# A change to a kernel

A Trainium2 kernel in Tile for eight cores. Each change is traced through the code before it is run; then its result is given, and at the end why.

## The inputs

From the reference program:

~~~python
D_MODEL = 1024
BATCH = 1
SEQ = 256
DEPTH = 1
N_ATTN_HEADS = 8
ATTN_HEAD_DIM = 64
ATTN_WIDTH = N_ATTN_HEADS * ATTN_HEAD_DIM
MOBA_BLOCK = 256
MOBA_TOPK = 3
Q_BLOCK = 128
GMLP_GROUPS = 8
GMLP_GROUP_DIM = 64
GMLP_WIDTH = GMLP_GROUPS * GMLP_GROUP_DIM
GMLP_CHUNK = 128
IN_SPLITS = (ATTN_WIDTH, 2 * ATTN_WIDTH, 3 * ATTN_WIDTH,
             3 * ATTN_WIDTH + GMLP_WIDTH, 3 * ATTN_WIDTH + 2 * GMLP_WIDTH,
             3 * ATTN_WIDTH + 2 * GMLP_WIDTH + D_MODEL)
IN_COLS = 3 * ATTN_WIDTH + 2 * GMLP_WIDTH + 2 * D_MODEL
PEER_HEADS = 8
PEER_N_KEYS = 128
PEER_N_EXPERTS = PEER_N_KEYS * PEER_N_KEYS
PEER_QUERY_DIM = 256
PEER_HALF = PEER_QUERY_DIM // 2
PEER_TOPK = 16
PEER_TOKEN_BLOCK = 128
ALPHA = float((2.0 * DEPTH) ** 0.25)
BETA = float((8.0 * DEPTH) ** -0.25)
LN_EPS = 1e-5
kernel_name = 'moba_gmlp_peer_deepnorm_adaln_block'
_drawn_inputs = setup_float32
def setup_float32(seed: int = 0) -> dict:
    key = jax.random.key(0)
    ks = jax.random.split(key, 24)
    L, D = DEPTH, D_MODEL
    nrm = lambda k, shape, s: jax.random.normal(k, shape, jnp.float32) * s
    return {
        'x': nrm(ks[0], (BATCH, SEQ, D), 1.0),
        'c': nrm(ks[1], (BATCH, D), 1.0),
        'w_cond': nrm(ks[2], (L, D, 6 * D), 0.2 * D ** -0.5),
        'b_cond': nrm(ks[3], (L, 6 * D), 0.01),
        'w_in': nrm(ks[4], (L, D, IN_COLS), D ** -0.5),
        'w_attn_up': nrm(ks[5], (L, ATTN_WIDTH, D), ATTN_WIDTH ** -0.5),
        'w_gmlp_up': nrm(ks[6], (L, GMLP_WIDTH, D), GMLP_WIDTH ** -0.5),
        'w_out': nrm(ks[7], (L, D, D), BETA * D ** -0.5),
        'sgu_ln_g': 1.0 + nrm(ks[8], (L, GMLP_GROUPS, GMLP_GROUP_DIM), 0.02),
        'sgu_ln_b': nrm(ks[9], (L, GMLP_GROUPS, GMLP_GROUP_DIM), 0.02),
        'w_spatial': nrm(ks[10], (L, GMLP_GROUPS, GMLP_CHUNK, GMLP_CHUNK), 0.5 * GMLP_CHUNK ** -0.5),
        'b_spatial': 1.0 + nrm(ks[11], (L, GMLP_GROUPS, GMLP_CHUNK), 0.02),
        'ln1_g': 1.0 + nrm(ks[12], (L, D), 0.02),
        'ln1_b': nrm(ks[13], (L, D), 0.02),
        'w_peer_q': nrm(ks[14], (L, D, PEER_HEADS * PEER_QUERY_DIM), D ** -0.5),
        'peer_sub_keys': nrm(ks[15], (L, PEER_HEADS, 2, PEER_N_KEYS, PEER_HALF), PEER_HALF ** -0.5),
        'peer_u': nrm(ks[16], (L, PEER_N_EXPERTS, D), D ** -0.5),
        'peer_v': nrm(ks[17], (L, PEER_N_EXPERTS, D), BETA),
        'ln2_g': 1.0 + nrm(ks[18], (L, D), 0.02),
        'ln2_b': nrm(ks[19], (L, D), 0.02),
    }
def setup_float32(seed=0):
    import zlib
    import numpy as np
    out = dict(_drawn_inputs(seed))
    spreads = {}
    factors = {'sgu_ln_g': 15.884,
     'sgu_ln_b': 17.181,
     'b_spatial': 3.417,
     'ln2_g': 24.55,
     'ln2_b': 23.992}
    for name, (base, spread) in spreads.items():
        noise = np.random.default_rng([zlib.crc32(name.encode()), seed]).standard_normal(out[name].shape)
        drawn = base * np.exp(spread * noise) if base else spread * noise
        out[name] = __import__('jax').numpy.asarray(drawn.astype(out[name].dtype))
    for name, factor in factors.items():
        out[name] = (out[name] * factor).astype(out[name].dtype)
    return out
def setup_inputs():
    return {k: jnp.asarray(v).astype(jnp.bfloat16) for k, v in setup_float32(0).items()}
~~~

## The kernel

This version passes the check below. Parts that the changes do not touch are left out, as marked.

~~~python
import ml_dtypes
import numpy as np
from concourse import mybir, bass
AX = ("core_a", "core_b", "hbm")
RG = [list(range(8))]
BF = mybir.dt.bfloat16
H = mybir.dt.float16
F32 = mybir.dt.float32
I32 = mybir.dt.int32
ALU = mybir.AluOpType
ACT = mybir.ActivationFunctionType
X_AXIS = mybir.AxisListType.X
ALPHA = float(2.0 ** 0.25)
# ... lines 14 to 31 left out
def _bias():
    q = np.arange(128)
    bias = np.full((8, 128, 384), -1e30, np.float32)
# ... lines 35 to 60 left out
def kernel(tc, ins, outs):
    nc = tc.nc
    V, S, G, T, Y = nc.vector, nc.scalar, nc.gpsimd, nc.tensor, nc.sync
# ... lines 64 to 67 left out
    cf_t = nc.inline_tensor(cf_np, name="const_f")
    SYNC = mybir.DependencyInfo(mybir.DependencyClass.Sync, mybir.DependencyReason.DATA)
    def after(inst, other):
        tc.add_manual_dep(inst.ins, other.ins.name, SYNC, reason="issue order of bulk loads")
        return inst
    from contextlib import ExitStack
    with ExitStack() as es:
# ... lines 75 to 78 left out
        PSW = es.enter_context(tc.psum_pool(name="psw", bufs=1))
        PSU = es.enter_context(tc.psum_pool(name="psu", bufs=2))
        PSB = es.enter_context(tc.psum_pool(name="psb", bufs=3))
        def sb(name, shape, dt, tag=None):
            return P1.tile(shape, dt, name=name, tag=tag or name)
        def ps(name, shape, dt=F32):
            return PSA.tile(shape, dt, name=name, tag="psa")
        def psu(name, shape, dt=F32):
            return PSU.tile(shape, dt, name=name, tag="psu")
        def psb(name, shape, dt=F32):
            return PSB.tile(shape, dt, name=name, tag="psb")
# ... lines 90 to 100 left out
        gs = [sb("gs0", [128, 8, 16, 16], H)]
        gr = [sb(f"gr{h}", [128, 8, 16, 16], H) for h in range(2)]
# ... lines 103 to 108 left out
        S.dma_start(out=cT[:], in_=ins["c"][0].unsqueeze(1))
        x_sb = sb("x_sb", [128, 2, 1024], BF, "xw0")
        xd = ins["x"][0]
        Y.dma_start(out=x_sb[:, 0, :], in_=xd[0:128, :])
        Y.dma_start(out=x_sb[:, 1, :], in_=xd[128:256, :])
        wc = sb("wc", [128, 6144], BF, "big")
        S.dma_start(out=wc[:, 0:2048], in_=ins["w_cond"][0][:, 0:2048])
        identb = sb("identb", [128, 128], BF)
        Y.dma_start(out=identb[:], in_=id_t[:, :])
        vrow = sb("vrow", [64, 128], BF)
        Y.dma_start(out=vrow[0:48, :], in_=ins["b_cond"][0].rearrange("(a p) -> a p", p=128))
        Y.dma_start(out=vrow[48:56, :], in_=ins["ln1_g"][0].rearrange("(a p) -> a p", p=128))
        Y.dma_start(out=vrow[56:64, :], in_=ins["ln1_b"][0].rearrange("(a p) -> a p", p=128))
        pid = Y.partition_id()
        wsrc = sb("wsrc", [128, 512], H)
        V.memset(wsrc[:], 0.0)
        onesb = sb("onesb", [1, 64], BF)
        G.memset(onesb[:], 1.0)
        negh = sb("negh", [128, 2], F32)
        G.memset(negh[:], -0.5)
        epst = sb("epst", [128, 1], F32)
        G.memset(epst[:], EPS)
        onesm = sb("onesm", [128, 128], BF)
        G.memset(onesm[:], 1.0 / 1024)
        ones1 = sb("ones1", [128, 128], BF)
        G.memset(ones1[:], 1.0)
        scr = sb("scr", [128, 1], F32)
        def rsqrt(o, v, n):
            V.tensor_scalar(o, v, EPS, None, op0=ALU.add)
            G.tensor_tensor(o, o, negh[:, 0:n], op=ALU.pow)
# ... lines 139 to 141 left out
        def xchg(dst, src, **kw):
            k = nx[0]
            nx[0] += 1
            inc = cc.remote_dma_broadcast_einops(dst, src, remote_sem=sem[k], **kw)
            cc.wait_inc(sem[k], inc, acquire=[dst])
        es.enter_context(tc.manual_schedule(engines={mybir.EngineType.PE, mybir.EngineType.DVE, mybir.EngineType.Activation, mybir.EngineType.Pool, mybir.EngineType.SP}))
        S.activation(scr[:], epst[:], ACT.Gelu)
        cth = sb("cth", [128, 1], F32)
        S.activation(cth[:], cT[:], ACT.Tanh, scale=0.5)
        cs = sb("cs", [128, 1], H)
        pwm = PSW.tile([128, 512], F32, name="pwm")
# ... lines 153 to 158 stand in the diff
        vg = sb("vg", [128, 16], F32)
        win = ins["w_in"][0].rearrange("(k p) c -> p k c", p=128)
        wqk = sb("wqk", [128, 8, 128], BF, "wqkd")
        wgu = sb("wgu", [128, 8, 64], BF)
        wvg = sb("wvg", [128, 8, 128], BF, "wvg_sE")
        wga = sb("wga", [128, 8, 128], BF, "wga_gt2r")
        wgg = sb("wgg", [128, 8, 128], BF, "wgg_x1z")
        Y.dma_start(out=wvg[:, :, 0:64], in_=win[:, :, bass.ds(pid * 64 + 1024, 64)])
        Y.dma_start(out=wvg[:, :, 64:128], in_=win[:, :, bass.ds(pid * 64 + 2048, 64)])
        xn = sb("xn", [128, 2, 1024], H, "xw1")
# ... lines 169 to 171 left out
        def xstats(i):
            for j in range(2):
                V.bn_stats(st[:, i, j, :], x_sb[:, i, 512 * j:512 * j + 512])
        def xaggr(i):
            V.bn_aggr(mv[:, i, :], st[:, i].rearrange("p a b -> p (a b)"))
            rsqrt(rs[:, i:i + 1], mv[:, i, 1:2], 1)
        def xnorm(i):
            V.tensor_scalar(xn[:, i, :], x_sb[:, i, :], mv[:, i, 0:1], rs[:, i:i + 1], op0=ALU.subtract, op1=ALU.mult)
        identh = sb("identh", [128, 128], H)
        xstats(0)
        nb = sb("nb", [128, 1], F32)
        V.scalar_tensor_tensor(cs[:], cth[:], 1.0, cT[:], op0=ALU.add, op1=ALU.mult)
        xaggr(0)
        G.tensor_scalar(nb[:], mv[:, 0, 0:1], rs[:, 0:1], -1.0, op0=ALU.mult, op1=ALU.mult)
        S.activation(xn[:, 0, :], x_sb[:, 0, :], ACT.Identity, scale=rs[:, 0:1], bias=nb[:])
        xstats(1)
        V.bn_aggr(mv[:, 1, :], st[:, 1].rearrange("p a b -> p (a b)"))
        V.tensor_scalar(vt8[:], vt_ps[:, 0:48], 0.125, None, op0=ALU.mult)
        rsqrt(rs[:, 1:2], mv[:, 1, 1:2], 1)
        V.tensor_scalar(vt8[:, 8:24], vt8[:, 8:24], 0.125, None, op0=ALU.add)
        V.tensor_scalar(vt8[:, 32:48], vt8[:, 32:48], 0.125, None, op0=ALU.add)
        pm1 = psu("pm1", [128, 16])
        for j in range(16):
            pm1_mm = T.matmul(pm1[:, j:j + 1], wc[:, 128 * j:128 * j + 128], cs[:], start=True, stop=True)
        warm(1)
        mp1 = V.scalar_tensor_tensor(modp1[:], pm1[:], 0.5, vt8[:, 0:16], op0=ALU.mult, op1=ALU.add)
        xchg(modr1[:], modp1[:], repeat="R p f -> S p R f")
        V.tensor_copy(identh[:], identb[:])
        V.tensor_copy(vg[:], vt_ps[:, 48:64])
        xnorm(1)
        after(Y.dma_start(out=wqk[:, :, 0:64], in_=win[:, :, bass.ds(pid * 64, 64)]), pm1_mm)
        Y.dma_start(out=wqk[:, :, 64:128], in_=win[:, :, bass.ds(pid * 64 + 512, 64)])
        wsp = sb("wsp", [128, 128], BF)
        Y.dma_start(out=wsp[:], in_=ins["w_spatial"][0, 0])
        bias = sb("bias", [128, 384], BF)
        Y.dma_start(out=bias[:], in_=bias_t[bass.ds(pid, 1), :, :].rearrange("a p f -> p (a f)"))
        Y.dma_start(out=wgu[:], in_=win[:, :, bass.ds(pid * 64 + 1536, 64)])
        bsp = sb("bsp", [1, 128], BF)
        sgb = sb("sgb", [128, 2, 64], BF)
        Y.dma_start(out=bsp[:], in_=ins["b_spatial"][0])
        Y.dma_start(out=sgb[:, 0, :], in_=ins["sgu_ln_g"][0].broadcast_to([128, 64]))
        Y.dma_start(out=sgb[:, 1, :], in_=ins["sgu_ln_b"][0].broadcast_to([128, 64]))
        Y.dma_start(out=wga[:], in_=win[:, :, bass.ds(pid * 128 + 2560, 128)])
        Y.dma_start(out=wgg[:], in_=win[:, :, bass.ds(pid * 128 + 3584, 128)])
        wup = sb("wup", [128, 8, 128], BF, "wup_s2")
        Y.dma_start(out=wup[0:64], in_=ins["w_attn_up"][0].rearrange("(r p) c -> p r c", p=64))
        Y.dma_start(out=wup[64:128], in_=ins["w_gmlp_up"][0].rearrange("(r p) c -> p r c", p=64))
        xo = sb("xo", [32, 1024], BF)
# ... lines 220 to 231 stand in the diff
        V.tensor_reduce(ms1[:], modr1[:].rearrange("p r c -> p c r"), axis=X_AXIS, op=ALU.add)
# ... lines 233 to 244 stand in the diff
        for n, k in enumerate(KO):
            T.matmul(pqk[:], wqk[:, k, :], hT[:, k, :], start=(n == 0), stop=(n == 7))
        def zmm(po, w, ks=range(8)):
            for k in ks:
                T.matmul(po, w[:, k, :], hT[:, k, :], start=(k == 0), stop=(k == 7))
        pS = [psb(f"pS{i}", [128, 256]) for i in range(2)]
        QT = ((0, 128), (128, 256))
        for i, (o, n) in enumerate(QT):
            T.matmul(pS[i][:, 0:n], identb[:], bias[:, o:o + n], start=True, stop=False)
        pwt = psu("pwt", [128, 128], BF)
        T.transpose(pwt[:], wspm[:], identb[:])
        pgu = psu("pgu", [128, 256])
        zmm(pgu[64:128, :], wgu, range(3))
# ... lines 258 to 267 stand in the diff
        vsb = sb("vsb", [128, 2, 64], H)
        wspT = sb("wspT", [128, 128], BF)
        pr_ = sb("pr_", [128, 384], F32)
# ... lines 271 to 292 stand in the diff
        S.activation(guT[64:128, :], pgu[64:128, :], ACT.Gelu)
        def soft(i):
            o, n = QT[i]
            V.reciprocal(sm[:, i:i + 1], sm[:, i:i + 1])
            V.tensor_scalar(prb[:, o:o + n], pr_[:, o:o + n], sm[:, i:i + 1], None, op0=ALU.mult)
            for b in range(n // 128):
                j = o // 128 + b
# ... lines 300 to 321 stand in the diff
        pat = ps("pat", [64, 256])
        T.matmul(pat[:, 0:128], vsb[:, 0, :], ptb[:, 0, :], start=True, stop=True)
        T.matmul(pat[:, 128:256], vsb[:, 0, :], ptb[:, 1, :], start=True, stop=False)
        T.matmul(pat[:, 128:256], vsb[:, 1, :], ptb[:, 2, :], start=False, stop=True)
        V.tensor_tensor(cat[64:128, :], psv[64:128, :], guT[64:128, :], op=ALU.mult)
        xchg(catr[64:128], cat[64:128, :], repeat="R p f -> S p R f")
        cat_s = S.copy(cat[0:64, :], pat[:])
# ... lines 329 to 338 stand in the diff
            return Y.dma_start(out=urs[il][:], in_=ins["peer_u"][0][128 * il:128 * il + 128, :])
        zmm(pgate2[:], wgg)
        S.activation(sg[:, 0, :], pgate[:], ACT.Tanh, scale=0.5)
# ... lines 342 to 348 stand in the diff
            r = V.scalar_tensor_tensor(modp2[g][:], pm2[:], 0.5, vt8[:, 16 + 16 * g:32 + 16 * g], op0=ALU.mult, op1=ALU.add)
            xchg(modr2[g][:], modp2[g][:], repeat="R p f -> S p R f")
# ... lines 351 to 357 stand in the diff
            return m
        g1m = mat("g1m", vg[:, 0:8])
        b1m = mat("b1m", vg[:, 8:16])
        x1z = sb("x1z", [128, 8, 2, 16, 4], H, "wgg_x1z")
        G.memset(x1z[:], 0.0)
        pxo = psu("pxo", [128, 8, 32], BF)
        for k in range(8):
            T.transpose(pxo[:, k, :], xo[:, 128 * k:128 * k + 128], identb[0:32, 0:32])
        xoT = sb("xoT", [128, 8, 32], H)
        S.activation(xoT[:], pxo[:], ACT.Copy, scale=ALPHA)
        S.activation(scr[:], epst[:], ACT.Sqrt)
        warm(2)
        pG = psb("pG", [128, 256])
        pA = psb("pA", [128, 256])
        for r in range(8):
            T.matmul(pG[:], wup[64:128, r, :], catr[64:128, r, :], start=(r == 0), stop=(r == 7))
        for r in range(8):
            T.matmul(pA[:], wup[0:64, r, :], catr[0:64, r, :], start=(r == 0), stop=(r == 7))
        m1 = sb("m1", [128, 256], H)
        m2 = sb("m2", [128, 256], H)
        V.scalar_tensor_tensor(m2[:], sg[:, 1, :], 1.0, pG[:], op0=ALU.add, op1=ALU.mult)
        V.scalar_tensor_tensor(m1[:], sg[:, 0, :], 1.0, pA[:], op0=ALU.add, op1=ALU.mult)
        V.tensor_tensor(mrg[:], m1[:], m2[:], op=ALU.add)
        po = gs[0][:].rearrange("p s a b -> p s (a b)").rearrange("p s (k t) -> p s k t", k=8)
        por = gr[1][:].rearrange("p s a b -> p s (a b)").rearrange("p s (k t) -> p s k t", k=8)
        for q in range(4):
            pop = (psb if q % 2 == 0 else ps)("pop", [128, 2, 256])
            for j in range(2):
                T.matmul(pop[:, j, :], wout[:, 256 * q + 128 * j:256 * q + 128 * j + 128], mrg[:], start=True, stop=True)
            o, i = po[:, :, 2 * q:2 * q + 2, :], pop[:].rearrange("p k (s t) -> p s k t", s=8)
# ... lines 388 to 405 stand in the diff
        def u_tr(il):
            pts[il] = psu("upt", [128, 8, 128], BF)
            for k in range(8):
                T.transpose(pts[il][:, k, :], urs[il][:, 128 * k:128 * k + 128], identb[:])
        def u_ev(il, E):
            if E == "V":
# ... lines 412 to 421 stand in the diff
                T.matmul(pO[g][:], identh[:], por[:, r, 4 * g:4 * g + 4, :], start=(r == 0), stop=(r == 7))
        def bc(v, n=8):
            return v.unsqueeze(2).broadcast_to([128, n, 32])
        def bcm(v):
            return v.unsqueeze(1).broadcast_to([128, 8, 32])
        def ln_T(nm, y, o, g, b, parts, after_mm):
            sq = sb(nm + "_sq", [128, 8, 32], BF)
            pst = ps(nm + "_st", [128, 32])
            pse = ps(nm + "_se", [128, 32])
            for lo, hi in parts():
                V.tensor_tensor(sq[:, lo:hi], y[:, lo:hi], y[:, lo:hi], op=ALU.mult)
                for k in range(lo, hi):
                    T.matmul(pst[:], onesm[:], y[:, k, :], start=(k == 0), stop=(k == 7))
                for k in range(lo, hi):
                    T.matmul(pse[:], onesm[:], sq[:, k, :], start=(k == 0), stop=(k == 7))
# ... lines 437 to 445 left out
            V.tensor_tensor(t[:, hv[0]], y[:, hv[0]], bcm(muh[:])[:, hv[0]], op=ALU.subtract)
            V.tensor_tensor(va[:], pse[:], mu2[:], op=ALU.subtract)
            S.activation(va[:], va[:], ACT.Sqrt, bias=epst[:])
            V.tensor_tensor(t[:, hv[1]], y[:, hv[1]], bcm(muh[:])[:, hv[1]], op=ALU.subtract)
            for s_ in hv:
                V.tensor_tensor(t[:, s_], t[:, s_], g[:, s_], op=ALU.mult)
            with nc.allow_low_precision(reason="the scale multiplies f16 data"):
                V.reciprocal(rd[:], va[:])
            for s_ in hv:
                V.tensor_tensor(t[:, s_], t[:, s_], bcm(rd[:])[:, s_], op=ALU.mult)
            return [V.tensor_tensor(o[:, s_], t[:, s_], b[:, s_], op=ALU.add) for s_ in hv]
        yf = sb("yf", [128, 8, 32], H)
        yy = sb("yy", [128, 8, 32], H)
        def y1_parts():
            for g in range(2):
                sl = slice(4 * g, 4 * g + 4)
                V.tensor_tensor(yf[:, sl], pO[g][:], bc(gt1h[:, sl], 4), op=ALU.mult)
# ... lines 463 to 514 stand in the diff
            Y.dma_start(out=g2b2[:, j, :], in_=ins[nm][0].rearrange("(c d) -> c d", c=4).unsqueeze(0).broadcast_to([16, 4, 256]))
        for il in range(12, 16):
            u_load(il)
        vw = sb("vw", [128, 16, 1024], BF, "wv")
        vq = [(d, q) for d in range(2) for q in range(4)]
        def v_load(n, gate=None):
            for _ in range(n):
                d, q = vq.pop(0)
                x = Y.dma_start(out=vw[:, 4 * q:4 * q + 4, 512 * d:512 * d + 512],
                                in_=ins["peer_v"][0][512 * q:512 * q + 512, 512 * d:512 * d + 512].rearrange("(a p) d -> p a d", p=128))
# ... lines 525 to 530 stand in the diff
        G.tensor_copy(cdi[:], cf[:, 580:580 + NC].unsqueeze(1).broadcast_to([128, 2, NC]))
        aidx = sb("aidx", [128, 16, 16], H)
        G.tensor_copy(aidx[:].rearrange("p a b -> p (a b)"), cf[:, 196:452])
        iotax = sb("iotax", [128, 128, 8], H)
        G.tensor_copy(iotax[:], cf[:, 0:128].unsqueeze(2).broadcast_to([128, 128, 8]))
        selm = cf[:, 128:196]
        qm = sb("qm", [128, 128], F32)
        G.tensor_copy(qm[:], cf[:, 452:580])
# ... lines 539 to 541 left out
        def aT(il, mid=None):
            pa = psb("pa", [128, 256])
            for k in range(8):
                if k == 4 and mid:
                    mid()
                T.matmul(pa[:], uT[:, il, k, :], h2v[:, k], start=(k == 0), stop=(k == 7))
            S.activation(ga[:, il, :], pa[:], ACT.Gelu)
        pq = [ps(f"pq{c}", [128, 256]) for c in range(2)]
        for g in range(2):
            for c in range(2):
                for k in range(4 * g, 4 * g + 4):
                    T.matmul(pq[c][:], wq[:, k, 128 * c:128 * c + 128], h2v[:, k], start=(k == 0), stop=(k == 7))
        V.tensor_copy(pqT[:, 0, :], pq[0][:])
        S.copy(pqT[:, 1, :], pq[1][:])
        sE = sb("sE", [128, 2, 2, 128], F32, "wvg_sE")
        s2 = sb("s2", [128, 2, 2, 128], F32, "wup_s2")
        top = sb("top", [128, 2, 2, 16], F32)
        def scores():
            for i in range(2):
                pss = ps("pss", [128, 2, 128])
                for c in range(2):
                    T.matmul(pss[:, c, :], pqT[:, c, 128 * i:128 * i + 128], kyT[:, c, :], start=True, stop=True)
                V.scalar_tensor_tensor(sE[:, i].rearrange("p a b -> p (a b)").bitcast(I32), pss[:].rearrange("p a b -> p (a b)").bitcast(I32),
# ... lines 565 to 571 stand in the diff
            V.max(top[:, i, c, 0:8], sE[:, i, c, :])
        for i, c in IC:
            V.match_replace(s2[:, i, c, :], top[:, i, c, 0:8], sE[:, i, c, :], -3e38)
        for i, c in IC:
            V.max(top[:, i, c, 8:16], s2[:, i, c, :])
        idi = sb("idi", [128, 2, 2, 16], I32)
        V.tensor_scalar(idi[:], top[:].bitcast(I32), 127, None, op0=ALU.bitwise_and)
        idx = [sb(f"idx{i}", [128, 2, 16, 16], H) for i in range(2)]
# ... lines 580 to 594 stand in the diff
        c2 = sb("c2", [128, 2, NC], F32)
        for i in range(2):
            V.max(best[:, i, 0:8], cand[:, i, :])
        for i in range(2):
            V.match_replace(c2[:, i], best[:, i, 0:8], cand[:, i, :], -3e38)
        for i in range(2):
            V.max(best[:, i, 8:16], c2[:, i])
        dx = sb("dx", [128, 2, 16], F32)
        ge = sb("ge", [128, 2, 16], F32)
        zs = sb("zs", [128, 2], F32)
        V.tensor_tensor(dx[:], best[:], best[:, :, 0:1].broadcast_to([128, 2, 16]), op=ALU.subtract)
        S.activation(dx[:], dx[:], ACT.Tanh, scale=-0.5)
        abi = sb("abi", [128, 2, 2, 16], I32)
        V.tensor_scalar(abi[:, :, 1], best[:].bitcast(I32), 15, None, op0=ALU.bitwise_and)
        V.tensor_scalar(abi[:, :, 0], best[:].bitcast(I32), 4, 15, op0=ALU.logical_shift_right, op1=ALU.bitwise_and)
        abb = sb("abb", [128, 2, 2, 16], H)
        V.tensor_copy(abb[:], abi[:])
        inft = sb("inft", [128, 2, 3, 16], H)
# ... lines 613 to 623 stand in the diff
            r = V.tensor_copy(info[i][:], pin[:])
            xchg(infor[i][:], info[i][:], rearrange="R (x k) (S t) -> S (R k) x t", sizes={"x": 3, "k": 16})
            return r
        u_tr(8)
        u_ev(8, "S")
        aT(4)
        u_tr(9)
        u_ev(9, "S")
# ... lines 632 to 656 stand in the diff
            def col(x):
                return infor[h][:, x, 8 * t8:8 * t8 + 8].unsqueeze(1).broadcast_to([128, 128, 8])
            V.tensor_tensor(oa[:], iotax[:], col(0), op=ALU.is_equal)
            (G if t8 == 0 else V).tensor_tensor(oa[:], oa[:], col(2), op=ALU.mult)
            V.tensor_tensor(ob[:], iotax[:], col(1), op=ALU.is_equal)
            return oa, ob
        gs_op = [None]
        def gmat(h, t8, o):
            oa, ob = o
            for b in range(2):
                pg = (psu if b else ps)("pg", [128, 4, 128])
                for q in range(4):
                    T.matmul(pg[:, q, :], ob[:, :, 4 * b + q], oa[:, :, 4 * b + q], start=True, stop=True)
                t0 = 8 * t8 + 4 * b
                gs_op[0] = S.copy(gs[h][:, :, :, t0:t0 + 4].rearrange("p s i t -> p (s i) t"), pg[:].rearrange("p t i -> p i t"))
        gav = ga[:].rearrange("p i (h r t) -> p i h r t", h=2, r=8)
        W = [sb(f"W{h}", [128, 16, 8, 16], H, f"xw{h}") for h in range(2)]
        def wmul(h):
            for i4 in range(4):
                V.tensor_tensor(W[h][:, 4 * i4:4 * i4 + 4], gav[:, 4 * i4:4 * i4 + 4, h], gr[h][:, :, 4 * i4:4 * i4 + 4, :].rearrange("p r i t -> p i r t"), op=ALU.mult)
# ... lines 677 to 702 stand in the diff
            for il in range(16):
                T.matmul(pv[:], W[h][:, il].rearrange("p r t -> p (r t)"), vw[:, il, lo:lo + n], start=(il == 0), stop=(il == 15))
            return pv
        def v_out(h, lo, n, pv):
            d, o = lo // 512, lo % 512
            V.tensor_tensor(pp[h][d][:, o:o + n], pv[:], gt2r[:, d, o:o + n], op=ALU.mult)
            xchg(pr[h][d][:, o:o + n], pp[h][d][:, o:o + n], rearrange="R (S t) d -> S (R t) d")
        epsr = sb("epsr", [1, 66], F32)
        G.memset(epsr[:], EPS)
        G.memset(epsr[:, 64:65], 0.0)
        G.memset(epsr[:, 65:66], 1.0)
        ov = out[0].flatten().rearrange("(r h q d) -> h q r d", r=8, h=2, q=64)
        class Finish:
            def __init__(self, h):
                self.h = h
                self.pf = psu("pf", [64, 256])
                self.mv = sb(f"mv3{h}", [64, 2], F32)
                T.matmul(self.pf[:], identh[:, 64 * h:64 * h + 64], x1row[:], start=True, stop=False)
            def sel(self, cs_):
                for c in cs_:
                    T.matmul(self.pf[:], selm[:, 3 - c:67 - c], pr[self.h][c // 2][:, 256 * (c % 2):256 * (c % 2) + 256],
                             start=False, stop=(c == 3))
            def stats(self):
                h = self.h
                junk = sb(f"junk{h}", [64, 256], BF)
                S.activation(junk[:], self.pf[:], ACT.Square, accum_out=self.mv[:, 1:2])
                V.tensor_reduce(self.mv[:, 0:1], self.pf[:], axis=X_AXIS, op=ALU.add)
            def mm(self):
                self.pms = ps("pms", [64, 2])
                T.matmul(self.pms[:], epsr[:, 0:64], epsr[:, 64:66], start=True, stop=False)
                T.matmul(self.pms[:], qm[0:64, 0:64], self.mv[:], start=False, stop=True)
            def end(self):
                h, pf, pms = self.h, self.pf, self.pms
                msq = sb(f"msq{h}", [64, 1], F32)
                nv = sb(f"nv{h}", [64, 1], F32)
                mt = sb(f"mt{h}", [64, 2], F32)
                S.activation(msq[:], pms[:, 0:1], ACT.Square)
                V.tensor_copy(mt[:], pms[:])
                S.activation(nv[:], msq[:], ACT.Sqrt, bias=mt[:, 1:2], scale=-1.0)
                yn = sb(f"yn{h}", [64, 256], F32)
                V.scalar_tensor_tensor(yn[:], pf[:], mt[:, 0:1], g2b2[:, 0, :], op0=ALU.subtract, op1=ALU.mult)
                V.reciprocal(nv[:], nv[:])
                V.scalar_tensor_tensor(fin[h][:], yn[:], nv[:], g2b2[:, 1, :], op0=ALU.mult, op1=ALU.add)
                xchg(finr[h][:], fin[h][:], repeat="R p f -> S p R f")
            def store(self):
                h = self.h
                Y.dma_start(out=ov[h], in_=finr[h][:])
        wmul(0)
        v_out(0, 0, 512, v_mm(0, 0, 512))
        wmul(1)
        v_out(0, 512, 512, v_mm(0, 512, 512))
        p = v_mm(1, 0, 512)
        f0 = Finish(0)
        f0.sel(range(4))
        v_out(1, 0, 512, p)
# ... lines 758 to 769 stand in the diff
        f1.stats()
        f1.mm()
        f1.end()
        f1.store()
~~~

## The check

Each version is built for the chip and then run in the instruction-level simulator with its race detector on. The run must end, and the outputs must be finite and agree with the reference within bounds. A version can fail by a data race, a semaphore race, a deadlock, NaN or inf, wrong values, a read of memory that it has not written, or a refusal by the build. The simulator fills memory that was never written with NaN and refuses most reads of bytes that still belong to an earlier tile. Tile gives a tile its slot at its first write; tiles of one tag take their slots in the order in which the code first writes them, while other ready work may be reordered; a deadlock over slots is found when the kernel is built.

## Change 1, to the kernel above

~~~diff
--- before.py
+++ after.py
@@ -153,6 +153,8 @@
         def warm(n):
             for _ in range(n):
                 T.matmul(pwm[:], wsrc[:, 0:128], wsrc[:], start=True, stop=True)
+        for _ in range(5):
+            T.matmul(pwm[:], wsrc[:, 0:128], x_sb[:, 1, 0:512], start=True, stop=True)
         vt_ps = psu("vt_ps", [128, 64], BF)
         T.transpose(vt_ps[:], vrow[:], identb[0:64, 0:64])
         vt8 = sb("vt8", [128, 48], F32)
@@ -220,12 +222,11 @@
         Y.dma_start(out=xo[:], in_=xd[bass.ds(pid * 32, 32), :])
         def load_wc(j):
             Y.dma_start(out=wc[:, 2048 + 1024 * j:3072 + 1024 * j], in_=ins["w_cond"][0][:, 2048 + 1024 * j:3072 + 1024 * j])
-        load_wc(0)
-        load_wc(1)
-        xt = [psb(f"xt{g}", [128, 2, 256], H) for g in range(2)] + [psu(f"xt{g}", [128, 2, 256], H) for g in range(2, 4)]
+        xb = [psb("xt0", [128, 2, 256], H), psb("xt1", [128, 2, 256], H), psu("xt2", [128, 2, 256], H), psu("xt3", [128, 1, 256], H), psb("xt4", [128, 1, 256], H)]
+        xt = [xb[k // 2][:, k % 2] for k in range(6)] + [xb[3][:, 0], xb[4][:, 0]]
         for i in range(2):
             for k in range(8):
-                T.transpose(xt[k // 2][:, k % 2, 128 * i:128 * i + 128], xn[:, i, 128 * k:128 * k + 128], identh[:])
+                T.transpose(xt[k][:, 128 * i:128 * i + 128], xn[:, i, 128 * k:128 * k + 128], identh[:])
         wspm = sb("wspm", [128, 128], BF)
         G.affine_select(wspm[:], wsp[:], pattern=[[-1, 128]], compare_op=ALU.is_ge, fill=0.0, base=0, channel_multiplier=1)
         ms1 = sb("ms1", [128, 16], F32)
@@ -233,12 +234,12 @@
         hT = sb("hT", [128, 8, 256], H, "hTgs")
         for k in range(8):
             if k in (0, 1, 4, 5, 6):
-                V.tensor_scalar(hT[:, k, :], xt[k // 2][:, k % 2, :], ms1[:, 8 + k:9 + k], ms1[:, k:k + 1], op0=ALU.mult, op1=ALU.add)
+                V.tensor_scalar(hT[:, k, :], xt[k], ms1[:, 8 + k:9 + k], ms1[:, k:k + 1], op0=ALU.mult, op1=ALU.add)
             else:
-                S.activation(hT[:, k, :], xt[k // 2][:, k % 2, :], ACT.Identity, bias=ms1[:, k:k + 1], scale=ms1[:, 8 + k:9 + k])
+                S.activation(hT[:, k, :], xt[k], ACT.Identity, bias=ms1[:, k:k + 1], scale=ms1[:, 8 + k:9 + k])
         pvg = ps("pvg", [128, 2, 128])
         pqk = ps("pqk", [128, 256])
-        KO = (0, 2, 1, 3, 4, 5, 7, 6)
+        KO = (0, 2, 1, 3, 4, 5, 6, 7)
         for n, k in enumerate(KO):
             for i in range(2):
                 T.matmul(pvg[:, i, :], hT[:, k, 128 * i:128 * i + 128], wvg[:, k, :], start=(n == 0 and i == 0), stop=(n == 7), skip_group_check=True)
@@ -258,10 +259,22 @@
         gv = sb("gv", [128, 2, 64], F32)
         S.activation(gv[:], pvg[:, :, 64:128], ACT.Gelu)
         S.activation(scr[:], epst[:], ACT.Exp)
+        st2 = sb("st2", [128, 2, 6], F32)
+        mv2 = sb("mv2", [128, 2, 2], F32)
+        rs2 = sb("rs2", [128, 2], F32)
+        vv = sb("vv", [128, 2, 64], H)
+        vvb = sb("vvb", [128, 2, 64], H)
+        for i in range(2):
+            V.bn_stats(st2[:, i, :], gv[:, i, :])
+        for i in range(2):
+            V.bn_aggr(mv2[:, i, :], st2[:, i, :])
+        rsqrt(rs2[:], mv2[:, :, 1], 2)
         qT = sb("qT", [64, 256], H)
         kT = sb("kT", [64, 256], H)
         V.tensor_scalar(qT[:], pqk[0:64, :], 0.125, None, op0=ALU.mult)
         V.tensor_copy(kT[:], pqk[64:128, :])
+        for i in range(2):
+            V.tensor_scalar(vv[:, i, :], gv[:, i, :], mv2[:, i, 0:1], rs2[:, i:i + 1], op0=ALU.subtract, op1=ALU.mult)
         for i, (o, n) in enumerate(QT):
             T.matmul(pS[i][:, 0:n], qT[:, 128 * i:128 * i + 128], kT[:, 0:n], start=False, stop=True)
         zmm(pgu[64:128, :], wgu, range(3, 8))
@@ -271,22 +284,14 @@
         prb = sb("prb", [128, 384], H)
         mx = sb("mx", [128, 2], F32)
         sm = sb("sm", [128, 2], F32)
-        st2 = sb("st2", [128, 2, 6], F32)
-        mv2 = sb("mv2", [128, 2, 2], F32)
-        rs2 = sb("rs2", [128, 2], F32)
-        vv = sb("vv", [128, 2, 64], H)
-        vvb = sb("vvb", [128, 2, 64], H)
         ptp = [psb(f"ptp{i}", [128, n // 128, 128], H) for i, (o, n) in enumerate(QT)]
         ptb = sb("ptb", [128, 3, 128], H)
-        for i in range(2):
-            V.bn_stats(st2[:, i, :], gv[:, i, :])
-        for i in range(2):
-            V.bn_aggr(mv2[:, i, :], st2[:, i, :])
-        rsqrt(rs2[:], mv2[:, :, 1], 2)
         for i, (o, n) in enumerate(QT):
             V.tensor_reduce(mx[:, i:i + 1], pS[i][:, 0:n], axis=X_AXIS, op=ALU.max, negate=True)
             S.activation(pr_[:, o:o + n], pS[i][:, 0:n], ACT.Exp, bias=mx[:, i:i + 1], accum_out=sm[:, i:i + 1])
+        V.tensor_tensor(vv[:], vv[:], sgb[:, 0:1, :].broadcast_to([128, 2, 64]), op=ALU.mult)
         V.tensor_copy(vsb[:], pvg[:, :, 0:64])
+        V.tensor_tensor(vvb[:], vv[:], sgb[:, 1:2, :].broadcast_to([128, 2, 64]), op=ALU.add)
         V.tensor_copy(wspT[:], pwt[:])
         S.activation(scr[:], epst[:], ACT.Gelu)
         guT = sb("guT", [128, 256], F32)
@@ -300,22 +305,16 @@
                 T.transpose(ptp[i][:, b, :], prb[:, 128 * j:128 * j + 128], identh[:])
         sg = sb("sg", [128, 2, 256], H)
         pgate = ps("pgate", [128, 256])
-        def vvn(i):
-            V.tensor_scalar(vv[:, i, :], gv[:, i, :], mv2[:, i, 0:1], rs2[:, i:i + 1], op0=ALU.subtract, op1=ALU.mult)
         psv = psu("psv", [128, 256])
         for i in range(2):
             T.matmul(psv[64:128, 128 * i:128 * i + 128], onesb[:], bsp[:], start=(i == 0), stop=False, skip_group_check=True)
         zmm(pgate[:], wga, range(3))
-        vvn(0)
         soft(0)
         zmm(pgate[:], wga, range(3, 6))
-        vvn(1)
         soft(1)
         zmm(pgate[:], wga, range(6, 8))
         pgate2 = psb("pgate2", [128, 256])
-        V.tensor_tensor(vv[:], vv[:], sgb[:, 0:1, :].broadcast_to([128, 2, 64]), op=ALU.mult)
         V.tensor_copy(ptb[:, 0:1], ptp[0][:])
-        V.tensor_tensor(vvb[:], vv[:], sgb[:, 1:2, :].broadcast_to([128, 2, 64]), op=ALU.add)
         V.tensor_copy(ptb[:, 1:3], ptp[1][:])
         for i in range(2):
             T.matmul(psv[64:128, 128 * i:128 * i + 128], vvb[:, i, :], wspT[:], start=False, stop=(i == 1), skip_group_check=True)
@@ -329,10 +328,8 @@
         xchg(catr[0:64], cat[0:64, :], repeat="R p f -> S p R f")
         wout = sb("wout", [128, 1024], BF, "wv")
         after(Y.dma_start(out=wout[:], in_=ins["w_out"][0]), cat_s)
-        load_wc(2)
-        load_wc(3)
-        keys = sb("keys", [128, 2, 128], BF)
-        Y.dma_start(out=keys[:], in_=ins["peer_sub_keys"][0, 0].rearrange("c n h -> n c h"))
+        for j in range(4):
+            load_wc(j)
         urs = {}
         def u_load(il):
             urs[il] = UR.tile([128, 1024], BF, name="ur", tag="ur")
@@ -342,7 +339,7 @@
         S.activation(sg[:, 1, :], pgate2[:], ACT.Tanh, scale=0.5)
         mods = sb("mods", [128, 32], F32)
         def mod_send(g):
-            pm2 = ps("pm2", [128, 16])
+            pm2 = (psb if g else ps)("pm2", [128, 16])
             for j in range(16):
                 w0 = 2048 + 2048 * g + 128 * j
                 T.matmul(pm2[:, j:j + 1], wc[:, w0:w0 + 128], cs[:], start=True, stop=True)
@@ -351,7 +348,6 @@
             return r
         def mod_recv(g):
             V.tensor_reduce(mods[:, 16 * g:16 * g + 16], modr2[g][:].rearrange("p r c -> p c r"), axis=X_AXIS, op=ALU.add)
-        mod_send(0)
         def mat(nm, col):
             m = sb(nm, [128, 8, 32], H)
             G.tensor_copy(m[:], col.unsqueeze(2).broadcast_to([128, 8, 32]))
@@ -388,18 +384,19 @@
             po_op = V.tensor_copy(o, i) if q % 2 == 0 else S.copy(o, i)
             if q % 2:
                 xchg(por[:, :, 2 * q - 2:2 * q + 2, :], po[:, :, 2 * q - 2:2 * q + 2, :], rearrange="R p S k t -> S p R k t")
-        mp_op = mod_send(1)
+        mod_send(0)
         mod_recv(0)
         gt1h = sb("gt1h", [128, 8], F32)
         V.tensor_scalar(gt1h[:], mods[:, 0:8], 0.5, None, op0=ALU.mult)
         sh2m = mat("sh2m", mods[:, 8:16])
-        u_load(0)
-        u_load(1)
-        after(u_load(2), mp_op)
-        u_load(3)
+        after(u_load(0), po_op)
+        for il in range(1, 4):
+            u_load(il)
         wq = sb("wq", [128, 8, 256], BF)
         Y.dma_start(out=wq[:], in_=ins["w_peer_q"][0].rearrange("(k p) c -> p k c", p=128))
-        for il in range(4, 8):
+        keys = sb("keys", [128, 2, 128], BF)
+        Y.dma_start(out=keys[:], in_=ins["peer_sub_keys"][0, 0].rearrange("c n h -> n c h"))
+        for il in range(4, 6):
             u_load(il)
         uT = sb("uT", [128, 16, 8, 128], BF)
         pts = {}
@@ -412,10 +409,6 @@
                 V.tensor_copy(uT[:, il], pts[il][:])
             else:
                 S.copy(uT[:, il], pts[il][:])
-        u_tr(0)
-        u_ev(0, "V")
-        u_tr(1)
-        u_ev(1, "S")
         pO = [psb(f"pO{g}", [128, 4, 32]) for g in range(2)]
         for g in range(2):
             for r in range(8):
@@ -463,52 +456,52 @@
                 V.tensor_tensor(yy[:, sl], yf[:, sl], xoT[:, sl], op=ALU.add)
                 yield 4 * g, 4 * g + 4
         def mid1():
-            u_tr(2)
-            mod_recv(1)
+            mod_send(1)
+            u_tr(0)
         sc2m = sb("sc2m", [128, 8, 32], H)
         gt2c = sb("gt2c", [128, 8], H)
         ln_T("l1", yy[:], yy[:], g1m[:], b1m[:], y1_parts, mid1)
-        G.tensor_copy(sc2m[:], mods[:, 16:24].unsqueeze(2).broadcast_to([128, 8, 32]))
-        G.tensor_copy(gt2c[:], mods[:, 24:32])
-        u_ev(2, "S")
-        u_tr(3)
-        u_ev(3, "S")
-        for c in range(4):
-            G.tensor_scalar(x1z[:, 2 * c:2 * c + 2, :, :, c], yy[:, 2 * c:2 * c + 2, :].rearrange("p k (h t) -> p k h t", h=2), ALPHA, None, op0=ALU.mult)
+        u_ev(0, "S")
+        u_tr(1)
+        u_ev(1, "S")
         gt2r = sb("gt2r", [128, 2, 512], H, "wga_gt2r")
         pgt = [psb(f"pgt{d}", [128, 512]) for d in range(2)]
         def mid2():
-            u_tr(4)
-            for d in range(2):
-                for k in range(4):
-                    T.matmul(pgt[d][:, 128 * k:128 * k + 128], gt2c[:, 4 * d + k:4 * d + k + 1].broadcast_to([128, 128]), identh[:], start=True, stop=True)
+            mod_recv(1)
+            G.tensor_copy(sc2m[:], mods[:, 16:24].unsqueeze(2).broadcast_to([128, 8, 32]))
+            G.tensor_copy(gt2c[:], mods[:, 24:32])
+            for c in range(4):
+                G.tensor_scalar(x1z[:, 2 * c:2 * c + 2, :, :, c], yy[:, 2 * c:2 * c + 2, :].rearrange("p k (h t) -> p k h t", h=2), ALPHA, None, op0=ALU.mult)
+            u_tr(2)
+            u_tr(3)
         h2_op = ln_T("l2", yy[:], h2[:], sc2m[:], sh2m[:], lambda: [(0, 4), (4, 8)], mid2)
         for g in range(2):
             xchg(h2r[:, :, 4 * g:4 * g + 4, :], h2[:, 4 * g:4 * g + 4, :], repeat="R p k t -> S p R k t")
+        u_ev(2, "S")
+        u_ev(3, "S")
         S.activation(scr[:], epst[:], ACT.Gelu)
-        u_ev(4, "V")
+        for d in range(2):
+            for k in range(4):
+                T.matmul(pgt[d][:, 128 * k:128 * k + 128], gt2c[:, 4 * d + k:4 * d + k + 1].broadcast_to([128, 128]), identh[:], start=True, stop=True)
         pxr = psb("pxr", [128, 256])
         for k in range(8):
             T.matmul(pxr[:, 128 * (k % 2):128 * (k % 2) + 128], x1z[:, k].rearrange("p h t c -> p (h t c)"), identh[:], start=(k == 0), stop=(k == 7), skip_group_check=True)
         x1row = sb("x1row", [128, 256], H)
+        V.tensor_copy(x1row[:], pxr[:])
         pkt = ps("pkt", [128, 2, 128], BF)
         for c in range(2):
             T.transpose(pkt[:, c, :], keys[:, c, :], identb[:])
+        u_tr(4)
         u_tr(5)
-        V.tensor_copy(x1row[:], pxr[:])
+        u_ev(4, "V")
+        u_ev(5, "V")
         kyT = sb("kyT", [128, 2, 128], BF)
         S.copy(kyT[:], pkt[:])
-        S.copy(gt2r[:, 0, :], pgt[0][:])
-        V.tensor_copy(gt2r[:, 1, :], pgt[1][:])
-        u_ev(5, "S")
-        u_tr(6)
-        u_ev(6, "V")
-        u_tr(7)
-        u_ev(7, "V")
-        after(u_load(8), h2_op[1])
+        for d in range(2):
+            S.copy(gt2r[:, d, :], pgt[d][:])
         cf = sb("cf", [128, 580 + NC], BF)
-        Y.dma_start(out=cf[:], in_=cf_t[:, :])
-        for il in range(9, 12):
+        after(Y.dma_start(out=cf[:], in_=cf_t[:, :]), h2_op[1])
+        for il in range(6, 12):
             u_load(il)
         g2b2 = sb("g2b2", [64, 2, 256], BF)
         for j, nm in enumerate(("ln2_g", "ln2_b")):
@@ -525,6 +518,7 @@
                 if gate is not None:
                     after(x, gate)
                     gate = None
+        v_load(2)
         nmask = sb("nmask", [128, 2, 128], I32)
         G.tensor_copy(nmask[:], cf[:, 0:128].unsqueeze(1).broadcast_to([128, 2, 128]))
         cdi = sb("cdi", [128, 2, NC], I32)
@@ -565,7 +559,11 @@
                                        -128, nmask[:].rearrange("p a b -> p (a b)"), op0=ALU.bitwise_and, op1=ALU.bitwise_or)
         aT(0, scores)
         aT(1)
+        u_tr(6)
+        u_ev(6, "S")
         aT(2)
+        u_tr(7)
+        u_ev(7, "S")
         aT(3)
         IC = [(i, c) for i in range(2) for c in range(2)]
         for i, c in IC:
@@ -580,15 +578,14 @@
         for i in range(2):
             G.tensor_copy(idx[i][:], idi[:, i].unsqueeze(3).broadcast_to([128, 2, 16, 16]))
         cand = sb("cand", [128, 2, NC], F32)
-        for i in range(2):
-            def pair(o, a0, na, nb):
-                V.tensor_tensor(cand[:, i, o:o + na * nb].rearrange("p (a b) -> p a b", a=na),
-                                top[:, i, 0, a0:a0 + na].unsqueeze(2).broadcast_to([128, na, nb]),
-                                top[:, i, 1, 0:nb].unsqueeze(1).broadcast_to([128, na, nb]), op=ALU.add)
-            pair(0, 0, 1, 16)
-            pair(16, 1, 3, 8)
-            pair(40, 4, 4, 3)
-            pair(52, 8, 8, 1)
+        def pair(o, a0, na, nb):
+            V.tensor_tensor(cand[:, :, o:o + na * nb].rearrange("p i (a b) -> p i a b", a=na),
+                            top[:, :, 0, a0:a0 + na].unsqueeze(3).broadcast_to([128, 2, na, nb]),
+                            top[:, :, 1, 0:nb].unsqueeze(2).broadcast_to([128, 2, na, nb]), op=ALU.add)
+        pair(0, 0, 1, 16)
+        pair(16, 1, 3, 8)
+        pair(40, 4, 4, 3)
+        pair(52, 8, 8, 1)
         candf = cand[:].rearrange("p a b -> p (a b)").bitcast(I32)
         V.scalar_tensor_tensor(candf, candf, -256, cdi[:].rearrange("p a b -> p (a b)"), op0=ALU.bitwise_and, op1=ALU.bitwise_or)
         best = sb("best", [128, 2, 16], F32)
@@ -613,11 +610,36 @@
         eq = [sb(f"eq{i}", [128, 2, 16, 16], H) for i in range(2)]
         def lookup(i):
             V.tensor_tensor(eq[i][:], abb[:, i].unsqueeze(2).broadcast_to([128, 2, 16, 16]), aidx[:].unsqueeze(1).broadcast_to([128, 2, 16, 16]), op=ALU.is_equal)
+            yield
             V.tensor_tensor(eq[i][:], eq[i][:], idx[i][:], op=ALU.mult)
+            yield
             V.tensor_tensor(eq[i][:, :, 0:8], eq[i][:, :, 0:8], eq[i][:, :, 8:16], op=ALU.add)
+            yield
             V.tensor_tensor(eq[i][:, :, 0:4], eq[i][:, :, 0:4], eq[i][:, :, 4:8], op=ALU.add)
+            yield
             V.tensor_tensor(eq[i][:, :, 0:2], eq[i][:, :, 0:2], eq[i][:, :, 2:4], op=ALU.add)
+            yield
             V.tensor_tensor(inft[:, i, 0:2], eq[i][:, :, 0], eq[i][:, :, 1], op=ALU.add)
+        def weights():
+            V.tensor_scalar(ge[:], dx[:], 1.0, None, op0=ALU.add)
+            yield
+            V.reciprocal(ge[:], ge[:])
+            yield
+            V.tensor_scalar(ge[:], ge[:], 2.0, -1.0, op0=ALU.mult, op1=ALU.add)
+            yield
+            V.tensor_reduce(zs[:], ge[:], axis=X_AXIS, op=ALU.add)
+            yield
+            V.reciprocal(zs[:], zs[:])
+            yield
+            V.tensor_tensor(inft[:, :, 2, :], ge[:], zs[:].unsqueeze(2).broadcast_to([128, 2, 16]), op=ALU.mult)
+        def weave(*gens):
+            gens = list(gens)
+            while gens:
+                for g in list(gens):
+                    try:
+                        next(g)
+                    except StopIteration:
+                        gens.remove(g)
         def send_info(i):
             pin = ps("pin", [48, 128], H)
             T.transpose(pin[:], inft[:, i].rearrange("p a b -> p (a b)"), identh[:])
@@ -632,25 +654,17 @@
         aT(5)
         u_tr(10)
         u_ev(10, "S")
-        V.tensor_scalar(ge[:], dx[:], 1.0, None, op0=ALU.add)
-        V.reciprocal(ge[:], ge[:])
-        V.tensor_scalar(ge[:], ge[:], 2.0, -1.0, op0=ALU.mult, op1=ALU.add)
-        V.tensor_reduce(zs[:], ge[:], axis=X_AXIS, op=ALU.add)
-        V.reciprocal(zs[:], zs[:])
-        V.tensor_tensor(inft[:, :, 2, :], ge[:], zs[:].unsqueeze(2).broadcast_to([128, 2, 16]), op=ALU.mult)
-        lookup(0)
+        weave(lookup(0), weights())
+        send_info(0)
+        weave(lookup(1))
+        aT(6)
         u_tr(11)
         u_ev(11, "S")
-        aT(6)
+        v_load(3, send_info(1))
         aT(7)
-        v_load(1, send_info(0))
-        lookup(1)
         u_tr(12)
         u_ev(12, "S")
         aT(8)
-        u_tr(13)
-        u_ev(13, "S")
-        v_load(3, send_info(1))
         def onehot(h, t8):
             oa = OH.tile([128, 128, 8], H, name="oa", tag="oa")
             ob = OH.tile([128, 128, 8], H, name="ob", tag="ob")
@@ -677,26 +691,28 @@
         gs.append(sb("gs1", [128, 8, 16, 16], H, "hTgs"))
         o00 = onehot(0, 0)
         o01 = onehot(0, 1)
+        gmat(0, 1, o01)
+        u_tr(13)
+        u_ev(13, "S")
+        aT(9)
+        gmat(0, 0, o00)
+        xchg(gr[0][:], gs[0][:], rearrange="R p S i t -> S p R i t")
+        v_load(3, gs_op[0])
+        o10 = onehot(1, 0)
+        o11 = onehot(1, 1)
         u_tr(14)
         u_ev(14, "S")
-        aT(9)
+        aT(10)
         u_tr(15)
         u_ev(15, "S")
-        aT(10)
-        gmat(0, 1, o01)
         aT(11)
-        gmat(0, 0, o00)
-        xchg(gr[0][:], gs[0][:], rearrange="R p S i t -> S p R i t")
-        v_load(4, gs_op[0])
-        o10 = onehot(1, 0)
-        o11 = onehot(1, 1)
         aT(12)
+        gmat(1, 1, o11)
         aT(13)
-        aT(14)
-        gmat(1, 1, o11)
-        aT(15)
         gmat(1, 0, o10)
         xchg(gr[1][:], gs[1][:], rearrange="R p S i t -> S p R i t")
+        aT(14)
+        aT(15)
         S.activation(scr[:], epst[:], ACT.Sqrt)
         def v_mm(h, lo, n):
             pv = psb("pv", [128, n])
@@ -758,12 +774,11 @@
         f0.stats()
         p = v_mm(1, 512, 256)
         f0.mm()
-        f1 = Finish(1)
-        f1.sel(range(2))
         v_out(1, 512, 256, p)
         f0.end()
         p = v_mm(1, 768, 256)
-        f1.sel([2])
+        f1 = Finish(1)
+        f1.sel(range(3))
         v_out(1, 768, 256, p)
         f0.store()
         f1.sel([3])
~~~

### Trace

1. Hunks, in order.
 - Warm-up: five matmuls into `pwm`, reading `wsrc` and `x_sb[:, 1, 0:512]`.
 - `load_wc(0/1)` leaves this spot; `xt` becomes five PSUM tiles, psb xt0, xt1, xt4 and psu xt2, xt3.
 - hT evictions read `xt[k]`; KO ends 6, 7.
 - bn_stats, bn_aggr, rsqrt and the `vv` scaling move up; the `sgb` multiply and add go around `vsb`; `vvn` is removed.
 - `wout`, then four `load_wc`; `keys` moves later.
 - `pm2` takes psb for g=1; `mod_send(0)` moves after the pop loop, `mod_send(1)` into `mid1`.
 - `u_load(0)` is gated on `po_op`; u_tr(0), u_tr(1) move to l1.
 - `mod_recv(1)`, `sc2m`, `gt2c`, `x1z` go into `mid2`; the pgt matmuls follow l2.
 - `cf` is gated on h2; loads 6..11 follow; `v_load(2)` comes early.
 - u_tr(6), u_tr(7) sit among the aTs.
 - `pair` covers both i; lookup and weights are woven; aT, u_tr, gmat and v_load are re-spaced.
 - f1 is created later, with `sel(range(3))`.

2. Warm-up. Is `T.matmul(pwm[:], wsrc[:, 0:128], x_sb[:, 1, 0:512], ...)` legal? It has an fp16 stationary and a bf16 moving operand. The pvg matmul already pairs `hT` (H) with `wvg` (BF). Output is 512 fp32, one 2 KiB bank. `wsrc` is zeroed by `V.memset` and `x_sb[:, 1]` is filled by the second x DMA, both earlier. `pwm` is not consumed in the printed lines.

3. xt indexing. For k=0..5, `xb[k // 2][:, k % 2]` gives xt0 (0,1), xt1 (2,3), xt2 (4,5); k=6 is `xb[3][:, 0]`, k=7 is `xb[4][:, 0]`. Each is [128,256], and `[:, 128*i:128*i+128]` gives 0:128, then 128:256. Every bank gets all its transposes before hT reads it, because Tile orders reads after writes. k=6 (DVE) and k=7 (ACT) now sit in different banks, so the bank rule in the Trainium skill's PSUM page is not stretched. KO still has eight distinct entries, with start at n=0 and stop at n=7.

4. psb slots (bufs=3), in order of first write: xt0, xt1, xt4, pS0, pS1, ptp0, ptp1, pgate2, pG, pA, pop(q0), pop(q2), pO0, pO1, pm2(1), pgt0, pgt1, pxr, pa(0)... Engines run in code order, so a cycle needs a first write that stands before a needed reader in the code.
 - pS0 waits for xt0 (hT k=0,1), earlier.
 - ptp0 waits for xt4 (ACT k=7), ptp1 for pS0's Exp, pgate2 for pS1's Exp: all earlier.
 - pO0 waits for pA (`m1`); pO1 for pop(q0)'s copy; pm2(1) for pop(q2)'s copy: earlier.
 - pgt0 and pgt1 wait for pO0 and pO1, read in `y1_parts` in l1; their matmuls now follow l2. pxr waits for pm2(1), read by the STT inside `mod_send(1)`.
 - pa(0), pa(1) and pa(2) wait between them for the two `S.copy(gt2r...)` and `V.tensor_copy(x1row...)`: all before aT(0).
 There is no backward wait.

5. psa. Its bufs line is left out. Would pm2(1) in `mid1` have clashed with pst and pse, which l1 still holds? `(psb if g else ps)` puts it elsewhere. The psa order up to pq1 is pvg, pqk, pgate, pat, pop(q1), pop(q3), pm2(0), l1_st, l1_se, l2_st, l2_se, pkt, pq0, pq1. With two slots, l1_st waits for pop(q3)'s `S.copy` and l1_se for pm2(0)'s STT, both earlier in code.

6. psu (bufs=2): vt_ps, pm1, xt2, xt3, pwt, pgu, psv, pxo, upt0, upt1, ... xt2 waits for `mp1`, xt3 for the `vg` copy. pwt waits for hT k=4,5, pgu for k=6. psv waits for the `wspT` copy, whose DVE predecessors need nothing from later code. upt0 waits for the `cat` product and upt1 for `xoT`. In `mid2`, u_tr(2) and u_tr(3) need u_ev(0) and u_ev(1), which stand before l2. u_tr(4) and u_tr(5) need u_ev(2), u_ev(3), directly after l2. u_tr(6) follows u_ev(4), u_ev(5). Later, upt12, pg(0,1), upt13, pg(0,0), upt14, upt15, pg(1,1), pg(1,0), pf0, pf1 each follow their evictions. No cycle forms.

7. Is `sc2m` read before it is written, now that it is in `mid2`? `after_mm` appears in none of the printed lines of `ln_T`, so its call lies in the left-out stretch 437–445. That stretch precedes `V.tensor_tensor(t[:, s_], t[:, s_], g[:, s_], ...)`, the first use of g. So the chain is: `mod_send(1)` in mid1, exchange, `mod_recv(1)`, `G.tensor_copy(sc2m...)`, then the multiply. `gt2c` and `x1z` are written there too, ahead of the pgt and pxr matmuls. yy is final after l1, and l2 outputs to h2.

8. wc columns. `mod_send(0)` reads 2048..4095, filled by load_wc(0) and (1); `mod_send(1)` reads 4096..6143, from (2) and (3). All four DMAs come earlier in code. Whether another tile has tag "big" is not printed. Exchange numbering shifts through `nx`, equally on every core, and the count is unchanged.

9. SP order: wout, wc×4, u_load 0–3, wq, keys, u_load 4–5, cf, u_load 6–11, g2b2, u_load 12–15, v_loads. UR's depth is not printed; try four. u_load(4) waits for u_tr(0) in mid1, which needs no later load. u_load(8) waits for u_tr(4), which needs keys (earlier). u_load(10) waits for u_tr(6), behind scores, needing cf and wq (earlier). u_load(15) waits for u_tr(11), which needs no v_load. v_load totals 2+3+3 = 8, matching `vq`. vw takes wout's slot after the pop matmuls.

10. Moved gMLP ops. st2 to vvb are declared before use; `sgb` was loaded earlier; the `vvb` add follows the multiply, which follows both scalings. psv's matmul still reads vvb later. `mp_op` and `vvn` have no use left.

11. `pair`. The output view is [128,2,na,nb]; in0 is top[:, :, 0, ...] with `unsqueeze(3)`, in1 `unsqueeze(2)`. For (52,8,8,1): na=8, nb=1, columns 52..59; the total is 16+24+12+8 = 60, the same layout. Three free dims: `eq[i]`'s is_equal already takes an operand with steps (16,0,1), so this pattern depth is in use.

12. Weave. lookup(0) and weights have six stages each and both run to exhaustion, so `inft[:, :, 2]` is complete before `send_info(0)`; lookup(1) completes before `send_info(1)`. aT covers 0..15 once, each after its u_ev. o10 and o11 follow both gmats of h=0.

13. f1. `sel(range(3))` reads pr[1][0] and pr[1][1][:, 0:256], received through v_out(1,0) and v_out(1,512), both issued earlier. `sel([3])` closes the group after v_out(1,768). PE does not wait on anything later.

14. Weighing: no fault is found. The riskiest new access is `sc2m` filled during l2, closed by `G.tensor_copy(sc2m[:], ...)` in `mid2` standing before the g multiply; next is pm2(1) beside l1's two psa tiles, closed by `(psb if g else ps)`. The residual doubt is in left-out tags and pool depths. The forecast is a pass.

Verdict before the run: it passes the check (chance of passing: 88 in 100).

### Result

The version passed the check.

## Why change 1 passed

A near version deadlocked:

~~~text
concourse.bass_interp.DeadlockException: Deadlock detected!
Tile pm2_585 (needed by I-586, InstMatmult from kernel.py::345) is waiting for a slot of tag 'psa' of pool 'psa' (bufs=2); all of that tag's slots are held by l1_se_562, l1_st_561.
If the tiles on a line above must be live at the same time, raise bufs= for their tag or give some of them another tag.
Core 0, ins I-587, InstMatmult from kernel.py::345 deadlocked waiting for instruction I-586, InstMatmult from kernel.py::345 to start in instruction I-587
Core 0, ins I-588, InstMatmult from kernel.py::345 deadlocked waiting for instruction I-586, InstMatmult from kernel.py::345 to start in instruction I-588
[cut]
~~~

From that version to this one:

~~~diff
--- before.py
+++ after.py
@@ -340,5 +340,5 @@
         mods = sb("mods", [128, 32], F32)
         def mod_send(g):
-            pm2 = ps("pm2", [128, 16])
+            pm2 = (psb if g else ps)("pm2", [128, 16])
             for j in range(16):
                 w0 = 2048 + 2048 * g + 128 * j
~~~

The change moves `mod_send(1)` into `mid1`, which `ln_T` calls while `l1_st` and `l1_se` are live. Both are allocated with `ps`, so both take tag "psa". The near version's message gives that tag as `bufs=2` and says all its slots are held by `l1_se_562` and `l1_st_561`.

There `pm2 = ps("pm2", [128, 16])` asked for a third psa slot. `pse` is still read after the callback, by `V.tensor_tensor(va[:], pse[:], mu2[:], op=ALU.subtract)`. PE and DVE are under `tc.manual_schedule`, so the pm2 matmuls could not get a slot that only later code frees. The build found the cycle.

In the passing version `(psb if g else ps)("pm2", [128, 16])` sends g=1 to psb, which has three buffers. By code order the psb tiles before it are pop of q=2, pO0 and pO1, and before those pop of q=0. With three slots pm2 follows pop q=2, whose evacuation into `po` stands before l1. The two pO tiles took the other two slots: pO0 the one that pA freed, pO1 the one that pop q=0 freed.

The kernel before the change called both `mod_send` outside `ln_T`, so psa was enough for it.

On a chip. No chip run of this version is shown, and a pass in the simulator leaves that open.

The trace in hindsight. The forecast was right, and step 5 decided it: it asked whether pm2 for g=1 would clash with `pst` and `pse` and closed this with the psb choice. Step 4 supplies the other half, "pm2(1) for pop(q2)'s copy: earlier", which the list of psb tiles bears out.

Step 5's "With two slots" was an assumption; the message's `bufs=2` settles it for psa. Step 7's wording, that `after_mm` "appears in none of the printed lines of `ln_T`", overlooks the printed signature, which names it as a parameter; what holds is that no printed line calls it.

Steps 7, 8 and 9 rest on left-out lines: the place of the `after_mm` call, the "big" tag, and the UR depth, taken as four. The pass shows that none of these breaks the checked run; the exact UR depth stays unprinted.

To carry over. When a change moves a helper that allocates a PSUM tile into a callback, count the tiles of its tag that are live at the call against bufs, and if it is given another tag, check that the slot it takes there is released by earlier code.
